# A change to a kernel

A Trainium2 kernel in Tile. Each change is traced through the code before it is run; then its result is given, and at the end why.

## The inputs

From the reference program:

~~~python
D_MODEL = 2048
BATCH = 1
SEQ = 256
DEPTH = 2
HEAD_DIM = 128
ROPE_THETA = 10000.0
BLOCK_Q = 128
EPS = 1e-6
NEG_INF = -1e30
A_HEADS = 8
A_KV_HEADS = 2
IDX_HEADS = 16
IDX_DIM = 128
IDX_TOPK = 256
CONV_CH = 1024
CONV_WIDTH = 31
C_HEADS = 8
N_BRANCH = 3
A_WIDTH = A_HEADS * HEAD_DIM
A_KV_WIDTH = A_KV_HEADS * HEAD_DIM
C_WIDTH = C_HEADS * HEAD_DIM
SPLITS = (A_WIDTH, A_KV_WIDTH, A_KV_WIDTH, A_WIDTH,
          IDX_HEADS * IDX_DIM, IDX_DIM, IDX_HEADS,
          2 * CONV_CH, CONV_CH,
          C_WIDTH, C_WIDTH, C_WIDTH, C_WIDTH,
          N_BRANCH * D_MODEL)
IN_WIDTH = sum(SPLITS)
kernel_name = "hybrid_dsa_conformer_stickbreak_block"
_drawn_inputs = setup_inputs
def setup_inputs(seed: int = 0) -> dict:
    key = jax.random.key(seed)
    ks = jax.random.split(key, 14)
    f32 = jnp.float32
    nrm = lambda k, shape, scale: jax.random.normal(k, shape, f32) * scale
    return {
        "x": nrm(ks[0], (BATCH, SEQ, D_MODEL), 1.0),
        "norm_w": 1.0 + nrm(ks[1], (DEPTH, D_MODEL), 0.02),
        "w_in": nrm(ks[2], (DEPTH, D_MODEL, IN_WIDTH), D_MODEL ** -0.5),
        "conv_w": nrm(ks[3], (DEPTH, CONV_WIDTH, 1, CONV_CH), CONV_WIDTH ** -0.5),
        "conv_b": nrm(ks[4], (DEPTH, CONV_CH), 0.01),
        "conv_ln_w": 1.0 + nrm(ks[5], (DEPTH, CONV_CH), 0.02),
        "conv_ln_b": nrm(ks[6], (DEPTH, CONV_CH), 0.01),
        "w_a_out": nrm(ks[7], (DEPTH, A_WIDTH, D_MODEL), A_WIDTH ** -0.5),
        "w_b_out": nrm(ks[8], (DEPTH, CONV_CH, D_MODEL), CONV_CH ** -0.5),
        "w_c_out": nrm(ks[9], (DEPTH, C_WIDTH, D_MODEL), C_WIDTH ** -0.5),
        "w_out": nrm(ks[10], (DEPTH, D_MODEL, D_MODEL), (2.0 * D_MODEL) ** -0.5),
        "final_norm_w": 1.0 + nrm(ks[11], (D_MODEL,), 0.02),
    }
def setup_inputs(seed=0):
    import zlib
    import numpy as np
    out = dict(_drawn_inputs(seed))
    spreads = {}
    factors = {'norm_w': 4.499, 'conv_b': 8.0, 'conv_ln_w': 8.0, 'conv_ln_b': 8.0, 'final_norm_w': 2.91}
    for name, (base, spread) in spreads.items():
        noise = np.random.default_rng([zlib.crc32(name.encode()), seed]).standard_normal(out[name].shape)
        drawn = base * np.exp(spread * noise) if base else spread * noise
        out[name] = __import__('jax').numpy.asarray(drawn.astype(out[name].dtype))
    for name, factor in factors.items():
        out[name] = (out[name] * factor).astype(out[name].dtype)
    return out
~~~

## The kernel

This version passes the check below. Parts that the changes do not touch are left out, as marked.

~~~python
from contextlib import ExitStack, nullcontext
from functools import partial
import concourse.bass as bass
import concourse.tile as tile
from concourse import mybir
from concourse._compat import with_exitstack
F32 = mybir.dt.float32
F32R = mybir.dt.float32r
U16 = mybir.dt.uint16
AF = mybir.ActivationFunctionType
ALU = mybir.AluOpType
AX = mybir.AxisListType
P = 128
S = 256
NT = S // P
D = 2048
KD = D // P
CW = 1024
KC = CW // P
DEPTH = 2
NH = 8
NIH = 16
TOPK = 64
TAPS = 31
PRE = 2
URGENT = 10 ** 6
EPS = 1e-6
NEG = -1e30
TAKEN = -3e38
RATES = (1.85, 1.85, 1.8, 1.9)
TURN = (8, 8)
EARLY = (4, 6)
LATE = (6, 6)
MERGED = ((3, 7), (3, 6), (3, 5))
FAST = ((2, 0), (0, 0), (0, 1))
SCALE = float(128 ** -0.5)
WI_SCALE = float(16 ** -0.5 * 128 ** -0.5)
O_QA, O_KA, O_VA, O_ZA = 0, 1024, 1280, 1536
O_QI, O_KI, O_WI = 2560, 4608, 4736
O_UA, O_UG, O_ZB = 4752, 5776, 6800
O_QC, O_KC, O_VC, O_ZC, O_G = 7824, 8848, 9872, 10896, 11920
P_CW, P_CB, P_LW, P_LB, P_END = 0, 248, 256, 264, 272
C_NW, C_X, C_ID, C_ONE, C_CB, C_SM, C_UP, C_COS, C_SIN, C_PR = (
    0, 32, 544, 672, 800, 1056, 1184, 1312, 1568, 1824)
C_END = C_PR + DEPTH * P_END
@with_exitstack
def trunk(ctx: ExitStack, tc: tile.TileContext, x, xt, w_in, w_a, w_b, w_c, w_out,
          fnw, consts, out):
    nc = tc.nc
    cp = ctx.enter_context(tc.tile_pool(name="consts", bufs=1))
    wp = ctx.enter_context(tc.tile_pool(name="weights", bufs=1))
    sp = ctx.enter_context(tc.tile_pool(name="slots", bufs=1))
    tp = ctx.enter_context(tc.tile_pool(name="temps", bufs=1))
    dp = ctx.enter_context(tc.tile_pool(name="scratch", bufs=1, space=bass.MemoryType.DRAM))
    ap = ctx.enter_context(tc.tile_pool(name="acc", bufs=2, space=bass.MemoryType.PSUM))
    mp = ctx.enter_context(tc.tile_pool(name="mm", bufs=2, space=bass.MemoryType.PSUM))
    cst = cp.tile([P, C_END], F32, name="cst")
    xin = x.rearrange("(t p) d -> p t d", p=P)
    first = [None]
    def queued():
        return tc.issue_after(first[0].ins) if first[0] is not None else nullcontext()
    idle = tp.tile([P, P], F32, tag="dg", bufs=1, name="idle")
    nc.vector.memset(idle, 0.0)
    eps = cp.tile([P, 1], F32, name="eps")
    nc.vector.memset(eps, EPS)
    ident = cst[:, C_ID:C_ID + P]
    upper = cst[:, C_UP:C_UP + P]
    ones = cst[:, C_ONE:C_ONE + P]
    upper_r, ones_r = (cp.tile([P, P], F32R, name=n) for n in ("upper_r", "ones_r"))
    def heads(a, n):
        return a.unsqueeze(1).to_broadcast([a.shape[0], n, a.shape[-1]])
# ... lines 72 to 76 left out
    uid = [0]
    def nm(s):
        uid[0] += 1
        return f"{s}_{uid[0]}"
    def slot(dt=F32):
        return sp.tile([P, KC, S], dt, tag="s8", bufs=12, name=nm("s8"))
    def big():
        return [slot(), slot()]
    def at(b, k):
        return b[k // KC][:, k % KC, :]
    def parts(n, own=()):
        own = list(own)
        return own + [slot(F32R).rearrange("p (k w) t -> p k w t", w=2) for _ in range(n // 4 - len(own))]
    def part(b, i, k, n=1, ts=slice(0, S)):
        return b[k // 4][:, k % 4:k % 4 + n, i, ts]
    def hi(b, k, n=1, ts=slice(0, S)):
        return part(b, 0, k, n, ts)
    def lo(b, k, n=1, ts=slice(0, S)):
        return part(b, 1, k, n, ts)
    def split_at(b, k, n, src, ts=slice(0, S)):
        split(hi(b, k, n, ts), lo(b, k, n, ts), src)
    def mm_tile():
        return mp.tile([P, 1024], F32, tag="mm", name=nm("mm"))
    def acc_tile():
        return ap.tile([P, 2, 512], F32, tag="acc", name=nm("acc"))
    def t4(dt=F32):
        return tp.tile([P, 1024], dt, tag="t4", bufs=8, name=nm("t4"))
    def ev():
        return tp.tile([P, 512], F32, tag="ev", bufs=3, name=nm("ev"))
    def small(w=16, bufs=8):
        return tp.tile([P, w], F32, tag=f"sm{w}", bufs=bufs, name=nm("sm"))
    waiting = []
    count = [0]
    stages = []
    def advance(e):
        try:
            e[1] = count[0] + next(e[0])
        except StopIteration:
            (stages if e in stages else turns).remove(e)
    turns = []
    def background(mm):
        for es in (turns, [e for e in stages if e[2]()][:wide[0]]):
            due = sorted((e for e in es if e[1] <= count[0]), key=lambda e: (e[3], e[1]))
            for e in due[:pace[0]]:
                with tc.issue_after(mm.ins), tc.issue_after(lows[0].ins), tc.issue_after(highs[0].ins):
                    advance(e)
    def settle():
        while turns:
            advance(turns[0])
    def words(slots):
        if slots:
            both = sp.tile([P, 4096], U16, tag="s8", bufs=12, name=nm("s8"))
            return both[:, :2048], both[:, 2048:]
        return tuple(tp.tile([P, 2048], U16, tag="t4", bufs=8, name=nm("t4")) for _ in range(2))
    def turn_in(src, dst, then=None, slots=True, turn=TURN, early=False):
        own, cols = words(slots)
        rows = own.rearrange("p (t w d) -> p t w d", t=NT, w=2)
        s16 = src.bitcast(U16).rearrange("p t (d w) -> p t d w", w=2)
        with tc.high_priority():
            for i in range(2):
                nc.scalar.copy(rows[:, :, i, :], s16[:, :, :, i])
        def steps():
            yield turn[0]
            with tc.high_priority() if turn in MERGED else nullcontext():
                for t in range(NT):
                    nc.sync.dma_start(cols.rearrange("p (g t) -> p g t", g=8)[:, :, t * P:(t + 1) * P],
                                      own[:, t * 1024:(t + 1) * 1024], transpose=True)
            yield turn[1]
            halves_ = cols.rearrange("p (w f t) -> p w f t", w=2, f=4)
            into = own.bitcast(F32).rearrange("p (f t) -> p f t", f=4) if dst is None else dst
            d16 = into.bitcast(U16).rearrange("p f (t w) -> p f t w", w=2)
            bound = turn == LATE or turn in MERGED
            with tc.issue_after(lows[0].ins) if bound else nullcontext(), tc.high_priority() if bound else nullcontext():
                nc.vector.tensor_copy(d16[:, :, :, 1], halves_[:, 1])
            with tc.issue_after(highs[0].ins) if bound else nullcontext(), tc.high_priority() if bound else nullcontext():
                (nc.vector.tensor_copy if early else nc.scalar.copy)(d16[:, :, :, 0], halves_[:, 0])
            more = None
            if dst is None:
                more = then(into, cols.bitcast(F32).rearrange("p (f t) -> p f t", f=4))
            elif then is not None:
                more = then()
            if hasattr(more, "send"):
                yield from more
        entry = [steps(), count[0], lambda: True, 0]
        turns.append(entry)
        advance(entry)
        return entry
    def start(gen, ready=lambda: True, rank=0):
        stages.append([gen, 0, ready, rank])
        return stages[-1]
    def finish():
        while stages:
            advance(stages[0])
    every = [1]
    pace = [1]
    wide = [2]
    sums = []
    def add_taps():
        while sums:
            sums.pop(0)()
    def drain(after):
        with tc.issue_after(after.ins):
            add_taps()
        if waiting and waiting[0][0] <= 0 and count[0] % every[0] == 0:
            with tc.issue_after(highs[0].ins):
                for f in waiting.pop(0)[1]:
                    f()
        for it in waiting:
            it[0] -= 1
    def flush():
        while waiting:
            for f in waiting.pop(0)[1]:
                f()
            add_taps()
        add_taps()
    newest = [None]
    landed = [None]
    lows = [None]
    highs = [None]
    def paced(dst, src):
        mark, copy = small(3, 12), small(5, 4)
        with tc.high_priority():
            nc.scalar.copy(mark, landed[0][:, 0, 0:3])
        seen = nc.gpsimd.tensor_copy(copy[:, :3], mark)
        with tc.issue_after(seen.ins):
            nc.gpsimd.dma_start(dst, src)
    def operands(shape):
        return tuple(wp.tile(shape, F32R, tag=t, bufs=3, name=nm(t)) for t in ("wh", "wl"))
    def load_unit(w, k0, kn, segs, dst=None):
        n = sum(c for _, c in segs)
        raw = wp.tile([P, kn, n], F32, tag="raw", bufs=6, name=nm("raw"))
        if dst is None:
            dst = operands([P, kn, n])
        count[0] += 1
        with tc.high_priority():
            o = 0
            for c0, c in segs:
                src = w[k0 * P:(k0 + kn) * P, c0:c0 + c].rearrange("(k p) c -> p k c", p=P)
                rows = slice(0, P)
                if count[0] == 2:
                    nc.scalar.dma_start(raw[:64, :, o:o + c], src[:64])
                    rows = slice(64, P)
                with queued():
                    dma = nc.sync.dma_start(raw[rows, :, o:o + c], src[rows])
                if count[0] <= 9:
                    first[0] = dma
                o += c
            if count[0] == 9:
                with queued():
                    first[0] = nc.sync.dma_start(cst[:, C_ID:], consts[:, C_ID:])
        return (raw, *dst)
    def high(u):
        with tc.high_priority():
            highs[0] = nc.scalar.copy(u[1], u[0])
        landed[0] = u[1].bitcast(F32)
    def low(u):
        with tc.high_priority():
            sub = nc.vector.tensor_sub(u[2], u[0], u[1].bitcast(F32))
        lows[0] = sub
        drain(sub)
    def unit(*args, **kw):
        u = load_unit(*args, **kw)
        high(u)
        low(u)
        return u[1:]
    def mult(o, lhsT, rhs, start, stop):
        newest[0] = nc.tensor.matmul(o, lhsT, rhs, start=start, stop=stop, skip_group_check=True)
        return newest[0]
    def chunk_T(w, c0, n, act, nk, t0=0):
        acc = acc_tile()
        nf = n // P
        nt = S - t0
        ku = min(8, 1024 // n)
        for k0 in range(0, nk, ku):
            wh, wl = unit(w, k0, ku, [(c0, n)])
            for k in range(ku):
                both = act[(k0 + k) // 4][:, (k0 + k) % 4, :, t0:]
                for f in range(nf):
                    mult(acc[:, f, :2 * nt].rearrange("p (w t) -> p w t", w=2), wh[:, k, f * P:(f + 1) * P],
                         both, k0 + k == 0, False)
            for k in range(ku):
                for f in range(nf):
                    mm = mult(acc[:, f, :nt], wl[:, k, f * P:(f + 1) * P], hi(act, k0 + k)[:, 0, t0:],
                              False, k0 + k == nk - 1)
            background(mm)
        return acc[:, :nf, :2 * nt]
    def total(acc, dst):
        with tc.high_priority():
            nt = acc.shape[2] // 2
            nc.scalar.copy(dst, acc[:, :, nt:])
            nc.vector.tensor_add(dst, acc[:, :, :nt], dst)
    def summed(acc):
        nf = acc.shape[1]
        v = ev()[:, :nf * acc.shape[2] // 2]
        v3 = v.rearrange("p (f t) -> p f t", f=nf)
        total(acc, v3)
        return v, v3
    def chunk_first(act, units):
        acc = acc_tile()
        for k0 in range(0, KD, 2):
            ks, between = units(k0)
# ... lines 278 to 280 left out
            for m, (n, (k, w_)) in enumerate(order):
                if m == len(ks) and between:
                    between()
                i, j = ((0, 0), (1, 0), (0, 1))[n]
                for t in range(NT):
                    mm = mult(acc[:, t, :], part(act, i, k)[:, 0, t * P:(t + 1) * P], w_[j],
                              k == 0 and n == 0, k == KD - 1 and n == 2)
            background(mm)
        return acc
    def token_products(accs, n, w_, act, k0, ku, nk, ts):
        for i, j in ((0, 0), (1, 0), (0, 1)):
            for t, acc in zip(ts, accs):
                for k in range(ku):
                    a = part(act, i, k0 + k, 1, slice(t * P, (t + 1) * P))[:, 0, :]
                    mm = mult(acc[:, :n], a, w_[j][:, k, :], k0 + k == 0 and i == 0 and j == 0,
                              k0 + k == nk - 1 and j == 1)
        return mm
    def chunk_steps(w, segs, act, nk, ku=2, whole=False):
        acc = acc_tile()
        n = sum(c for _, c in segs)
        accs = [acc[:, t, :] for t in range(NT)]
        for k0 in range(0, nk, ku):
            background(token_products(accs, n, unit(w, k0, ku, segs), act, k0, ku, nk, range(NT)))
            yield
        return acc if whole else accs
    def chunk_W(w, c0, act):
        acc = acc_tile()
        for k0 in range(0, KD, 2):
            background(token_products([acc[:, t, :] for t in range(NT)], 512, unit(w, k0, 2, [(c0, 512)]), act, k0, 2, KD,
                                      range(NT)))
        return acc
    def chunk_N(*args, **kw):
        steps = chunk_steps(*args, **kw)
        while True:
            try:
                next(steps)
            except StopIteration as e:
                return e.value
    def rsqrt_mean(ssum, n, buf=None):
        w_ = ssum.shape[-1]
        if buf is None:
            buf = small(8)[:, :4 * w_]
        if not isinstance(buf, tuple):
            buf = tuple(buf[:, i * w_:(i + 1) * w_] for i in range(4))
        r, m, a, b = buf
        with tc.high_priority(offset=URGENT):
            nc.scalar.activation(r, ssum, AF.Sqrt, scale=1.0 / n, bias=eps)
            nc.vector.tensor_scalar(m, ssum, 1.0 / n, EPS, op0=ALU.mult, op1=ALU.add)
            nc.vector.reciprocal(r, r)
            nc.vector.tensor_mul(a, r, r)
            nc.vector.scalar_tensor_tensor(b, m, -0.5, a, op0=ALU.mult, op1=ALU.mult)
            nc.vector.scalar_tensor_tensor(r, b, 1.5, r, op0=ALU.add, op1=ALU.mult)
        return r
    def warm_sqrt():
        d = small(1, 2)
        tc.keep_in_program_order(nc.scalar.activation(d, eps, AF.Sqrt))
    def diag_cols(r):
        dg = tp.tile([P, S], F32, tag="dg", bufs=1, name=nm("dg"))
        with tc.high_priority(offset=URGENT):
            for t in range(NT):
                nc.vector.tensor_scalar(dg[:, t * P:(t + 1) * P], ident, r[:, t:t + 1], None, op0=ALU.mult)
        return dg
    def split(h, l, src):
        nc.scalar.copy(h, src)
        nc.vector.tensor_sub(l, src, h.bitcast(F32))
    def pair(n):
        return tuple(tp.tile([P, n], F32R, tag=t, bufs=2, name=nm(t)) for t in ("ph", "pl"))
    def rope(acc, dst, halves=None):
        a, a3 = summed(acc)
        nh, nt = a3.shape[1:]
        dst = a3 if dst is None else dst
        sw = ev()[:, :nh * nt]
        with tc.high_priority():
            nc.scalar.copy(sw[0:64, :], a[64:128, :])
            nc.scalar.copy(sw[64:128, :], a[0:64, :])
            s3 = sw.rearrange("p (h t) -> p h t", h=nh)
            nc.vector.tensor_mul(dst, a3, cos2[:, :nh, S - nt:])
            nc.vector.tensor_mul(s3, s3, sin2[:, :nh, S - nt:])
            nc.vector.tensor_add(dst, dst, s3)
            if halves is not None:
                halves(dst)
    def complete(e):
        while e in stages or e in turns:
            advance(e)
    def gate_steps(c0, o, b, w, hx, done, park=None, slots=(True, True), turn=TURN, need=(), ks=(0, 4)):
        def gated(k, z, v):
            for e in need:
                complete(e)
            nc.scalar.activation(v, z, AF.Silu)
            yield 1
            nc.vector.scalar_tensor_tensor(z, v, 0.5, o[:, k:k + 4, :], op0=ALU.mult, op1=ALU.mult)
            yield 1
            if park is None:
                b.extend(parts(4))
                h_, l_ = hi(b, k, 4), lo(b, k, 4)
            else:
                h_, l_ = v.bitcast(F32R), z.bitcast(F32R)
            nc.scalar.copy(h_, z)
            yield 1
            nc.vector.tensor_sub(l_, z, h_.bitcast(F32))
            if park is not None:
                for i, v_ in enumerate((h_, l_)):
                    nc.gpsimd.dma_start(park[:, k:k + 4, i], v_)
        for k in ks:
            a = yield from chunk_steps(w, [(c0 + k * P, 512)], hx, KD, whole=True)
            done.append(turn_in(a, None, partial(gated, k), slots[k // 4], turn))
    def gate(*args, **kw):
        done = []
        for _ in gate_steps(*args, done, **kw):
            pass
        return done
# ... lines 392 to 406 left out
    def x_squares(xc, ssq, q, ts, offset=URGENT):
        n = xc[0].shape[-1]
        sq = ev()
        with tc.high_priority(offset=offset):
            for xt, t in zip(xc, ts):
                nc.scalar.activation(sq[:, :n], xt, AF.Square, accum_out=ssq[:, t, q:q + 1])
    def x_turn(xc, ps=None, k0=0, k1=4):
        if ps is None:
            ps = mm_tile().rearrange("p (k t) -> p k t", t=S)
        for kk in range(k0, k1):
            for i in range(NT):
                nc.tensor.transpose(ps[:, kk, i * P:(i + 1) * P], xc[:, i, kk * P:(kk + 1) * P], ident)
        return ps
    def x_parts(ps, xn, k, nw, n):
        xT, ux = xn
        xs = xT[k // KC][:, k % KC:k % KC + n, :]
        nc.vector.tensor_mul(xs, ps, nw[:, k:k + n].unsqueeze(2).to_broadcast([P, n, S]))
        split_at(ux, k, n, xs)
    def ssq_total(ssq):
        s = small(2)[:, :ssq.shape[1]]
        with tc.high_priority(offset=URGENT):
            nc.vector.reduce_sum(s, ssq, axis=AX.X)
        return s
    x1 = dp.tile([NT, P, D], F32, name="x1")
    parked = [dp.tile([P, KC, 2, S], F32R, name=f"parked{b}") for b in range(3)]
    gates = [dp.tile([NT, P, D], F32, name=f"gates{b}") for b in range(3)]
    xn = (big(), parts(KD))
    def load_x(k):
        with tc.high_priority(offset=URGENT), queued():
            dma = nc.sync.dma_start(xn[0][k // KC][:, k % KC:k % KC + 2, :], xt[:, k:k + 2, :])
        first[0] = dma
    with tc.high_priority(offset=URGENT):
        for c0, c1 in ((0, C_X + S), (C_X + S, C_ID)):
# ... lines 440 to 443 left out
    for layer in range(DEPTH):
# ... lines 445 to 449 left out
        rb = tp.tile([P, S], F32, tag="rb", bufs=1, name=nm("rb"))
        seg = [[(O_UG, 512)], [(O_UA, 512)]]
        with tc.manual_schedule(engines={nc.vector.engine}), ExitStack() as order:
            def x_pair(k, xT=xT, layer=layer):
                if layer == 0 and k == 0:
                    return cst[:, C_X:C_ID].rearrange("p (k t) -> p k t", k=2)
                return xT[k // KC][:, k % KC:k % KC + 2, :]
            def scale_x(i):
                k = i * 2
                xs = x_pair(k)
                if layer:
                    nc.vector.tensor_mul(xs, xs, heads(rb, 2))
                else:
                    for j in range(2):
                        nc.vector.scalar_tensor_tensor(xs[:, j, :], xs[:, j, :], nw[:, k + j:k + j + 1], rb,
                                                       op0=ALU.mult, op1=ALU.mult)
                nc.scalar.copy(hi(hx, k, 2), xs)
            def low_x(i):
                k = i * 2
                xs = x_pair(k)
                nc.vector.tensor_sub(lo(hx, k, 2), xs, hi(hx, k, 2).bitcast(F32))
            def spread(v):
                rps = mm_tile()
                with tc.high_priority(offset=URGENT), tc.issue_after(newest[0].ins):
                    nc.tensor.matmul(rps[:, :S], ones, v, start=True, stop=True)
                nc.scalar.copy(rb, rps[:, :S])
            def roots(v):
                rps = mm_tile()
                with tc.high_priority(offset=URGENT), tc.issue_after(newest[0].ins):
                    for t in range(NT):
                        nc.tensor.matmul(rps[:, t:t + 1], v[:, t * P:(t + 1) * P], ones[:, :1], start=True, stop=True)
                state["r"] = rsqrt_mean(rps[:, :NT], D)
                state["dg"] = diag_cols(state["r"])
# ... lines 483 to 500 left out
            def load(n=1):
                for _ in range(n):
                    if todo:
                        loaded.append(load_unit(w, *todo.pop(0)))
            def convert(n=1):
                for _ in range(n):
                    if loaded:
                        u = loaded.pop(0)
                        high(u)
                        low(u)
                        ready.append(u)
            def advance_units(k0):
                load()
                convert()
                return next_unit(k0), None
            def next_unit(k0):
                _, wh, wl = ready.pop(0)
                return [(k0 + k, (wh[:, k, :], wl[:, k, :])) for k in range(wh.shape[1])]
            state = {}
            def x_high(k):
                for j in range(k, k + 2):
                    nc.scalar.activation(hi(ux, j)[:, 0, :], x_pair(k)[:, j - k, :], AF.Copy, scale=nw[:, j:j + 1])
            def x_low(k):
                for j in range(k, k + 2):
                    nc.vector.scalar_tensor_tensor(lo(ux, j)[:, 0, :], x_pair(k)[:, j - k, :], nw[:, j:j + 1],
                                                   hi(ux, j)[:, 0, :].bitcast(F32), op0=ALU.mult, op1=ALU.subtract)
# ... lines 527 to 540 left out
            def step(k):
                x_high(k)
                high(loaded[0])
                x_low(k)
                for n in range(2 if k == 2 else 1):
                    if n:
                        high(loaded[0])
                    low(loaded[0])
                    ready.append(loaded.pop(0))
                for q in {4: (0,), 6: (2, 4), 8: (6,), 10: (8,), 12: (10, 12), 14: (14,)}.get(k, ()):
                    x_square(q)
# ... lines 552 to 569 left out
                    def between():
                        step(2)
                        load_x(6)
                        load()
# ... lines 574 to 586 left out
            def start_1(k0):
                if k0 == 2:
                    x_parts(x_turn(tail), xn, 12, nw, 4)
                if k0 == 14:
                    state["r"] = rsqrt_mean(ssq_total(ssq), D)
                    state["dg"] = diag_cols(state["r"])
                return advance_units(k0)
# ... lines 594 to 612 left out
        for j in range(2):
# ... lines 614 to 628 left out
            def begin(j=j, yT=yT, cv=cv, pr=pr):
                for q in reversed(range(TAPS)):
                    waiting.append([4, [partial(taps, yT, cv, pr, j * 4, q)]])
                    if q % 8 == 0:
                        waiting.append([4, []])
            turn_in(u, yT[:, j * 4:j * 4 + 4, :], begin, turn=(TURN, EARLY)[j == 0], early=True)
        qcT = slot()
# ... lines 636 to 647 left out
        def diag(b):
            return (b[:, :512].rearrange("p (h t) -> p h t", h=2)[:, :, 0:P],
                    b[:, 512:768].rearrange("p (h t) -> p h t", h=2))
# ... lines 651 to 703 left out
        pace[0], wide[0] = 2, 2
# ... lines 705 to 708 left out
        ki = tp.tile([P, 2 * S], F32R, tag="ki", bufs=1, name=nm("ki")).rearrange("p (i c t) -> p i c t", i=2, c=1)
# ... lines 710 to 724 left out
        def spin(q4):
            for h in range(0, 4, 2):
                a3 = q4[:, h:h + 2, :]
                yield 1
                s3 = ev().rearrange("p (h t) -> p h t", h=2)
                nc.scalar.copy(s3[0:64], a3[64:128])
                nc.scalar.copy(s3[64:128], a3[0:64])
                yield 1
                nc.vector.tensor_mul(a3, a3, cos2)
                nc.vector.tensor_mul(s3, s3, sin2)
                yield 1
                nc.vector.tensor_add(a3, a3, s3)
# ... lines 737 to 739 left out
        pace[0], wide[0], every[0] = 1, 4, 10 ** 6
# ... lines 741 to 769 left out
        def chosen(sc, bs, cb):
            for n in range(TOPK // 8):
                m8 = small(8)[-sc.shape[0]:]
                nc.vector.max(m8, sc)
                nc.vector.match_replace(sc, m8, sc, TAKEN)
                if n % 2:
                    yield 1
            nc.vector.tensor_scalar(bs, sc, -2e38, NEG, op0=ALU.is_gt, op1=ALU.mult)
            nc.vector.tensor_tensor(bs, bs, cb, op=ALU.min)
        def early(b, j):
            for _ in early_steps(b, j):
                pass
        three = ((0, 0), (0, 1), (1, 0))
        def index_near(qa2=qa2, ki=ki, wp_=wp_, bias=bias):
            cb = cst[:, C_CB + P:C_CB + S]
            sc = tp.tile([P, S], F32, tag="sc", bufs=2, name=nm("sc"))
            bs = tp.tile([P, S], F32, tag="bias", bufs=2, name=nm("bias"))
# ... lines 787 to 811 left out
        def index_far(qb2=qb2, ki=ki, wi=wi, bias=bias):
            cb = cst[:, C_CB:C_CB + S]
            sc = tp.tile([P, S], F32, tag="sc", bufs=2, name=nm("sc"))
            bs = tp.tile([P, S], F32, tag="bias", bufs=2, name=nm("bias"))
# ... lines 816 to 834 left out
        start(index_near())
        def early_steps(b, j):
            a = yield from chunk_steps(w, [(O_G + b * D + j * 512, 512)], hx, KD)
            sg_ = t4().rearrange("p (t d) -> p t d", t=NT)
            with tc.high_priority():
                for t in range(NT):
                    nc.scalar.activation(sg_[:, t, :], a[t], AF.Tanh, scale=0.5)
            nc.gpsimd.dma_start(gates[b][:, :, j * 512:(j + 1) * 512].rearrange("t p d -> p t d"), sg_)
        def attend(t, c, qaT=qaT, kaT=kaT, va=va, bias=bias):
# ... lines 844 to 870 left out
            for s in range(t + 1):
                    nc.sync.dma_start(cols.rearrange("p (g t) -> p g t", g=8)[:, :, s * P:(s + 1) * P],
                                      own[:, s * 1024:(s + 1) * 1024], transpose=True)
            yield 5
            c16 = cols.rearrange("p (w q s k) -> p w s q k", w=2, q=4, s=NT)
# ... lines 876 to 885 left out
            for s in range(t + 1):
                for i, (u, v) in enumerate(((va[0], ph), (va[0], pl), (va[1], ph))):
                    nc.tensor.matmul(po[:, :512], u[:, s, c * P:(c + 1) * P], v[:, s * 512:(s + 1) * 512],
                                     start=s == 0 and i == 0, stop=s == t and i == 2)
            nc.scalar.copy(qaT[:, c * 4:c * 4 + 4, ts_], po[:, :512].rearrange("p (h t) -> p h t", h=4))
        sparse = []
        for t in range(NT):
            for c in range(2):
                sparse.append(start(attend(t, c), lambda t=t, bias=bias: t in bias))
        def conv_norm(cv=cv, pr=pr):
            work = t4()
            ph_ = pair(512)[0]
            def fold(w_, first, second):
                w4 = w_.rearrange("p (c t) -> p c t", c=4)
                nc.vector.tensor_add(w4, first, second)
                nc.vector.tensor_add(w_[:, :512], w_[:, :512], w_[:, 512:])
                nc.vector.tensor_add(w_[:, :S], w_[:, :S], w_[:, S:2 * S])
                h, l = ph_[:, :S], ph_[:, S:2 * S]
                nc.scalar.activation(h, w_[:, :S], AF.Copy, scale=1.0 / CW)
                nc.vector.scalar_tensor_tensor(l, w_[:, :S], 1.0 / CW, h.bitcast(F32), op0=ALU.mult, op1=ALU.subtract)
            def means():
                ps = mm_tile()
                for i in range(2):
                    nc.tensor.matmul(ps[:, :S], ones_r, ph_[:, i * S:(i + 1) * S], start=i == 0, stop=i == 1)
                return ps
            fold(work, cv[:, :4, :], cv[:, 4:, :])
            yield 5
            ps = means()
            sq = [t4().rearrange("p (c t) -> p c t", c=4) for _ in range(2)]
            for i in range(2):
                cs = cv[:, i * 4:i * 4 + 4, :]
                nc.vector.tensor_sub(cs, cs, heads(ps[:, :S], 4))
                nc.scalar.activation(sq[i], cs, AF.Square)
                yield 1
            fold(work, *sq)
            yield 5
            vs = means()
            r = rsqrt_mean(vs[:, :S], 1, t4())
            for i in range(2):
                cs = cv[:, i * 4:i * 4 + 4, :]
                yield 1
                nc.vector.tensor_mul(cs, cs, heads(r, 4))
                yield 1
                for c in range(4):
                    cc = i * 4 + c
                    lw, lb = pr[:, P_LW + cc:P_LW + cc + 1], pr[:, P_LB + cc:P_LB + cc + 1]
                    nc.scalar.activation(cs[:, c, :], cs[:, c, :], AF.Silu, bias=lb, scale=lw)
        normed = start(conv_norm(), lambda: not waiting and not sums, 1)
        for j in range(4):
            pace[0] = 1 + j // 2
            early(1, j)
        mix = [slot(F32R).rearrange("p a b -> p (a b)").rearrange("p (k i t) -> p k i t", k=KC, i=2)
               for _ in range(4)]
        def mixtures():
            for h in range(2):
                f = []
                for u in range(2):
                    v = t4().rearrange("p (k t) -> p k t", k=4)
                    nc.vector.tensor_add(v, hx[2 * u + h][:, :, 0, :].bitcast(F32), hx[2 * u + h][:, :, 1, :].bitcast(F32))
                    f.append(v)
                (a11, a21), (a12, a22) = ((v[:, :, :P], v[:, :, P:]) for v in f)
                m1, m2 = (t4().rearrange("p (n k t) -> p n k t", n=2, k=4) for _ in range(2))
                yield 1
                for n, (o, x_, y_, op) in enumerate((
                        (m1[:, 0], a21, a22, ALU.subtract), (m1[:, 1], m1[:, 0], a11, ALU.subtract),
                        (m2[:, 0], a12, m1[:, 1], ALU.add), (m2[:, 1], a11, a21, ALU.subtract))):
                    nc.vector.tensor_tensor(o, x_, y_, op=op)
                    split(mix[n][:, 4 * h:4 * h + 4, 0, :], mix[n][:, 4 * h:4 * h + 4, 1, :], o)
                    yield 1
        start(mixtures(), rank=1)
        gated = {2: gate(O_ZC, qcT, [], w, hx, park=parked[2], slots=(True, False))}
        gated[0] = []
        za = gate_steps(O_ZA, qaT, [], w, hx, gated[0], park=parked[0], slots=(False, False), turn=LATE, need=sparse)
        for _ in range(KC):
            next(za)
        gb = []
        fast = FAST
        gated[1] = []
        zb = gate_steps(O_ZB, cv, gb, w, hx, gated[1], slots=(False, False), turn=LATE, need=[normed])
        flush()
        finish()
        pace[0], wide[0] = 1, 2
        mg = [v.rearrange("p a b -> p (a b)").rearrange("p (j t d) -> p j t d", j=2, t=NT) for v in big()]
        def turn(j, mg=mg):
            yield 3
            ps = mm_tile().rearrange("p (k t) -> p k t", t=S)
            for kk in range(4):
                for t in range(NT):
                    nc.tensor.transpose(ps[:, kk, t * P:(t + 1) * P], mg[j // 2][:, j % 2, t, kk * P:(kk + 1) * P],
                                        ident)
            mx[j], = parts(4)
            with tc.high_priority():
                split_at(mx, j * 4, 4, ps)
        mx = [None] * 4
        def turned(j, z, v):
            split_at(mx, j * 4, 4, z)
        back = []
        def unpark(b):
            for e in gated[b]:
                complete(e)
            g = parts(KC)
            back[:0] = [partial(paced, g[k // 4][:, k % 4], parked[b][:, k]) for k in range(KC)]
            return g
        kind = [0]
        def combine():
            kind[0] = 2
            yield from za
            yield from zb
            yield from early_steps(2, 2)
            for e in gated[1]:
                complete(e)
            gx = gb
            for n, b in enumerate((1, 2, 0)):
                if n == 1:
                    kind[0] = 3
                    gx = unpark(2)
                    yield from early_steps(2, 3)
                if n == 2:
                    gx = ahead
                kind[0] = min(n, 1)
                for j in range(4):
                    if n == 1 and j == 3:
                        ahead = unpark(0)
                    need = (b, j // 2) if (b, j // 2) in fast else None
                    if need != fast[-1]:
                        sg_ = t4().rearrange("p (t d) -> p t d", t=NT)
                        fetch(need, partial(paced, sg_, gates[b][:, :, j * 512:(j + 1) * 512].rearrange("t p d -> p t d")))
                    y = yield from chunk_steps((w_a, w_b, w_c)[b][layer], [(j * 512, 512)], gx, KC, whole=True)
                    if need == fast[-1]:
                        sg_ = fetch(need, lambda: kept_res[j % 2])
                    with tc.high_priority():
                        dst = mg[j // 2][:, j % 2]
                        if n == 0:
                            nc.vector.scalar_tensor_tensor(dst, sg_, 1.0, y, op0=ALU.add, op1=ALU.mult)
                        else:
                            nc.vector.scalar_tensor_tensor(sg_, sg_, 1.0, y, op0=ALU.add, op1=ALU.mult)
                            if n == 1:
                                nc.gpsimd.dma_start(dst, sg_, accum_op=ALU.add)
                            else:
                                nc.vector.tensor_add(dst, dst, sg_)
                    if n == 2 and j < 3:
                        mx[j], = parts(4)
                        turn_in(mg[j // 2][:, j % 2], None, partial(turned, j), False, MERGED[j])
                    elif n == 2:
                        start(turn(j))
        kept_res = []
        def fetch(need, f):
            while need is not None and any(g == need for g, _ in fast_):
                advance_fast()
            if need is not None and need != fast[-1]:
                while back:
                    back.pop(0)()
            return f()
        def mixed(n):
            return lambda i, k: mix[n][:, k, i, :]
        def plain(t, k0):
            return lambda i, k: part(hx, i, k0 + k, 1, slice(t * P, (t + 1) * P))[:, 0, :]
        def product(o, act, u, w_, onto=False):
            for n, (i, j) in enumerate(((0, 0), (1, 0), (0, 1))):
                for k in range(2):
                    mult(o, act(i, 2 * u + k), w_[j][:, k, :], u == 0 and n == 0 and k == 0 and not onto,
                         u == 3 and n == 2 and k == 1)
        def summands(a_, b_, op=ALU.add, dst=None):
            o = t4().rearrange("p (k c) -> p k c", k=2) if dst is None else dst
            with tc.high_priority(), tc.issue_after(lows[0].ins):
                nc.vector.tensor_tensor(o, a_, b_, op=op)
            return o
        def halves(src):
            u = (src, *operands([P, 2, 512]))
            high(u)
            low(u)
            return u[1:]
        def strassen(b, jj):
            c0 = O_G + b * D + jj * 1024
            kept = []
            pa, pb = mm_tile(), mm_tile()
            o1, o5, o6, o7 = pa[:, :512], pa[:, 512:], pb[:, :512], pb[:, 512:]
            def block(k0, c, u):
                return load_unit(w, k0 + 2 * u, 2, [(c0 + c, 512)], dst=(None, None))[0]
            def firsts(u):
                pair_ = block(0, 0, u), block(0, 512, u)
                return *pair_, summands(*pair_)
            b11, b12, s5 = firsts(0)
            yield 1
            for u in range(4):
                product(o1, plain(0, 0), u, halves(b11))
                yield 1
                product(o5, mixed(0), u, halves(s5))
                b22 = block(KC, 512, u)
                s6 = tp.tile([P, 1024], F32, tag=("ph", "pl")[u % 2], bufs=2, name=nm("s6")).rearrange(
                    "p (k c) -> p k c", k=2)
                summands(s5, b22, dst=s6)
                kept.append(s6)
                yield 2
                product(o6, mixed(1), u, halves(s6))
                s7 = summands(b12, b22)
                yield 2
                product(o7, mixed(3), u, halves(s7))
                if u < 3:
                    b11, b12, s5 = firsts(u + 1)
                yield 2
            res = [t4().rearrange("p (t d) -> p t d", t=NT) for _ in range(2)]
            c11, c21, c12, c22 = (r[:, t, :] for r in res for t in range(NT))
            with tc.high_priority():
                nc.scalar.copy(c11, o1)
                nc.vector.tensor_add(c21, o6, c11)
                nc.vector.tensor_add(c22, o7, c21)
                nc.vector.tensor_sub(c22, o5, c22)
                nc.scalar.activation(c22, c22, AF.Tanh, scale=0.5)
            yield 3
            for u in range(4):
                b21 = block(KC, 0, u)
                product(o1, plain(0, KC), u, halves(b21), True)
                s4 = summands(kept[u], b21, dst=kept[u])
                yield 1
                product(o7, plain(1, KC), u, halves(s4), True)
                yield 2
                product(o5, mixed(2), u, halves(block(KC, 512, u)), True)
                yield 1
            with tc.high_priority():
                nc.scalar.activation(c11, o1, AF.Tanh, scale=0.5)
                nc.vector.tensor_sub(c12, o5, c21)
                nc.vector.tensor_add(c21, o7, c21)
                nc.scalar.activation(c12, c12, AF.Tanh, scale=0.5)
                nc.scalar.activation(c21, c21, AF.Tanh, scale=0.5)
            if (b, jj) == fast[-1]:
                kept_res.extend(res)
                return
            for q in range(2):
                j = jj * 2 + q
                back.extend(partial(paced, gates[b][t, :, j * 512:(j + 1) * 512], res[q][:, t, :])
                            for t in range(NT))
            yield 3
        fast_ = [((b, jj), strassen(b, jj)) for b, jj in fast]
        def advance_fast():
            try:
                return next(fast_[0][1])
            except StopIteration:
                fast_.pop(0)
                return 0
        owed = 0
        for _ in combine():
            owed += RATES[kind[0]]
            for _ in range(2):
                if back:
                    back.pop(0)()
            while owed >= 0 and fast_:
                owed -= advance_fast()
        last = layer == DEPTH - 1
        warm_sqrt()
        if last:
            ssq = small(10).rearrange("p (t j) -> p t j", t=NT)
            xf = [slot(), slot()]
            xfr = [v.rearrange("p a b -> p (a b)") for v in xf]
            fw = slot()
            fwr = fw.rearrange("p a b -> p (a b)")
            nc.sync.dma_start(fwr, fnw.partition_broadcast(P))
        else:
            ssq = small(8).rearrange("p (t j) -> p t j", t=NT)
            xn = (big(), parts(KD))
        nwn = cst[:, C_NW + (DEPTH - 1) * KD:C_NW + DEPTH * KD]
        def residual(c0, n):
            xc = t4()[:, :NT * n].rearrange("p (t d) -> p t d", t=NT)
            if layer == 0:
                nc.sync.dma_start(xc, xin[:, :, c0:c0 + n])
            else:
                nc.sync.dma_start(xc, x1[:, :, c0:c0 + n].rearrange("t p d -> p t d"))
            return xc
        def emit_x(xc, accs, q, c0, ts):
# ... lines 1155 to 1158 left out
            if last:
                sq = ev()
                for t in ts:
                    with tc.high_priority(offset=URGENT):
                        nc.scalar.activation(sq[:, :n], xc[:, t, :], AF.Square, accum_out=ssq[:, t, q:q + 1])
                    nc.vector.tensor_mul(xfr[t][:, c0:c0 + n], xc[:, t, :], fwr[:, c0:c0 + n])
            else:
                x_squares([xc[:, t, :] for t in ts], ssq, q, ts)
                if q < 3:
                    turn_in(xc, None, lambda z, v: x_parts(z, xn, c0 // P, nwn, 4), False, MERGED[2])
        def store_x(xc, c0):
            if not last:
                n = xc.shape[-1]
                nc.scalar.dma_start(x1[:, :, c0:c0 + n].rearrange("t p d -> p t d"), xc)
        for q in range(3 if last else 4):
            c0 = q * 512
            tail = residual(c0, 512)
            a = chunk_N(w_out[layer], [(c0, 512)], mx, KD)
            emit_x(tail, a, q, c0, list(range(NT)))
            store_x(tail, c0)
        if not last:
            continue
        c0, n = 1536, 256
        xc = residual(c0, n)
        a = chunk_N(w_out[layer], [(c0, n)], mx, KD, ku=4)
        emit_x(xc, [v[:, :n] for v in a], 3, c0, list(range(NT)))
        c0, n = D - S, S
        xc = residual(c0, n)
        oh, ol = ([slot(F32R), slot(F32R)] for _ in range(2))
        for k0 in range(0, KD, 4):
            ks = slice(k0 % KC, k0 % KC + 4)
            unit(w_out[layer], k0, 4, [(c0, n)], dst=(oh[k0 // KC][:, ks, :], ol[k0 // KC][:, ks, :]))
        for t in range(NT):
            acc = acc_tile()[:, 0, :]
            for k0 in range(0, KD, KC):
                token_products([acc], n, (oh[k0 // KC], ol[k0 // KC]), mx, k0, KC, KD, [t])
            emit_x(xc, [acc[:, :n]], 4, c0, [t])
            r = rsqrt_mean(ssq_total(ssq[:, t:t + 1, :]), D)
            for j in range(4):
                js = slice(j * 512, (j + 1) * 512)
                with tc.high_priority(offset=URGENT):
                    if j % 2:
                        nc.scalar.mul(xfr[t][:, js], xfr[t][:, js], r)
                    else:
                        nc.vector.tensor_scalar(xfr[t][:, js], xfr[t][:, js], r, None, op0=ALU.mult)
                    nc.sync.dma_start(out[t * P:(t + 1) * P, js], xfr[t][:, js])
# ... lines 1205 to 1222 left out
def kernel(x, norm_w, w_in, conv_w, conv_b, conv_ln_w, conv_ln_b, w_a_out, w_b_out, w_c_out, w_out,
# ... lines 1224 to 1227 left out
    def col(a, k):
        return np.asarray(a).reshape(DEPTH, k, P).transpose(2, 0, 1)
# ... lines 1230 to 1239 left out
    for name, a in ins.items():
        a = np.ascontiguousarray(a)
        arrays[f"in_{name}_dram"] = a
        args.append(nc.dram_tensor(f"in_{name}_dram", a.shape, mybir.dt.from_np(a.dtype), kind="ExternalInput").ap())
    args.append(nc.dram_tensor("out_0_dram", (S, D), F32, kind="ExternalOutput").ap())
# ... lines 1245 to 1249 left out
~~~

## The check

Each version is built for the chip and then run in the instruction-level simulator with its race detector on. The run must end, and the outputs must be finite and agree with the reference within bounds. A version can fail by a data race, a semaphore race, a deadlock, NaN or inf, wrong values, a read of memory that it has not written, or a refusal by the build. The simulator fills memory that was never written with NaN and refuses most reads of bytes that still belong to an earlier tile. Tile gives a tile its slot at its first write; tiles of one tag take their slots in the order in which the code first writes them, while other ready work may be reordered; a deadlock over slots is found when the kernel is built.

## Change 1, to the kernel above

~~~diff
--- before.py
+++ after.py
@@ -27,12 +27,12 @@
 EPS = 1e-6
 NEG = -1e30
 TAKEN = -3e38
-RATES = (1.85, 1.85, 1.8, 1.9)
+RATES = (2.6, 2.6, 2.6, 2.6)
 TURN = (8, 8)
 EARLY = (4, 6)
 LATE = (6, 6)
 MERGED = ((3, 7), (3, 6), (3, 5))
-FAST = ((2, 0), (0, 0), (0, 1))
+FAST = ((2, 0), (2, 1), (0, 0), (0, 1))
 SCALE = float(128 ** -0.5)
 WI_SCALE = float(16 ** -0.5 * 128 ** -0.5)
 O_QA, O_KA, O_VA, O_ZA = 0, 1024, 1280, 1536
@@ -52,7 +52,7 @@
     sp = ctx.enter_context(tc.tile_pool(name="slots", bufs=1))
     tp = ctx.enter_context(tc.tile_pool(name="temps", bufs=1))
     dp = ctx.enter_context(tc.tile_pool(name="scratch", bufs=1, space=bass.MemoryType.DRAM))
-    ap = ctx.enter_context(tc.tile_pool(name="acc", bufs=2, space=bass.MemoryType.PSUM))
+    ap = ctx.enter_context(tc.tile_pool(name="acc", bufs=1, space=bass.MemoryType.PSUM))
     mp = ctx.enter_context(tc.tile_pool(name="mm", bufs=2, space=bass.MemoryType.PSUM))
     cst = cp.tile([P, C_END], F32, name="cst")
     xin = x.rearrange("(t p) d -> p t d", p=P)
@@ -97,8 +97,14 @@
         split(hi(b, k, n, ts), lo(b, k, n, ts), src)
     def mm_tile():
         return mp.tile([P, 1024], F32, tag="mm", name=nm("mm"))
+    turn_of = [0]
+    lent = [None]
     def acc_tile():
-        return ap.tile([P, 2, 512], F32, tag="acc", name=nm("acc"))
+        turn_of[0] = 1 - turn_of[0] if lent[0] is None else 1 - lent[0]
+        return ap.tile([P, 2, 512], F32, tag=("acc", "acd")[turn_of[0]], name=nm("acc"))
+    def lend():
+        lent[0] = 1 - turn_of[0]
+        return ap.tile([P, 2, 512], F32, tag=("acc", "acd")[lent[0]], name=nm("acc"))[:, 0, :]
     def t4(dt=F32):
         return tp.tile([P, 1024], dt, tag="t4", bufs=8, name=nm("t4"))
     def ev():
@@ -193,13 +199,13 @@
     landed = [None]
     lows = [None]
     highs = [None]
-    def paced(dst, src):
+    def paced(dst, src, **kw):
         mark, copy = small(3, 12), small(5, 4)
         with tc.high_priority():
             nc.scalar.copy(mark, landed[0][:, 0, 0:3])
         seen = nc.gpsimd.tensor_copy(copy[:, :3], mark)
         with tc.issue_after(seen.ins):
-            nc.gpsimd.dma_start(dst, src)
+            nc.gpsimd.dma_start(dst, src, **kw)
     def operands(shape):
         return tuple(wp.tile(shape, F32R, tag=t, bufs=3, name=nm(t)) for t in ("wh", "wl"))
     def load_unit(w, k0, kn, segs, dst=None):
@@ -301,7 +307,7 @@
         accs = [acc[:, t, :] for t in range(NT)]
         for k0 in range(0, nk, ku):
             background(token_products(accs, n, unit(w, k0, ku, segs), act, k0, ku, nk, range(NT)))
-            yield
+            yield k0 + ku == nk
         return acc if whole else accs
     def chunk_W(w, c0, act):
         acc = acc_tile()
@@ -931,7 +937,7 @@
                     lw, lb = pr[:, P_LW + cc:P_LW + cc + 1], pr[:, P_LB + cc:P_LB + cc + 1]
                     nc.scalar.activation(cs[:, c, :], cs[:, c, :], AF.Silu, bias=lb, scale=lw)
         normed = start(conv_norm(), lambda: not waiting and not sums, 1)
-        for j in range(4):
+        for j in range(2):
             pace[0] = 1 + j // 2
             early(1, j)
         mix = [slot(F32R).rearrange("p a b -> p (a b)").rearrange("p (k i t) -> p k i t", k=KC, i=2)
@@ -952,7 +958,7 @@
                     nc.vector.tensor_tensor(o, x_, y_, op=op)
                     split(mix[n][:, 4 * h:4 * h + 4, 0, :], mix[n][:, 4 * h:4 * h + 4, 1, :], o)
                     yield 1
-        start(mixtures(), rank=1)
+        mixing = start(mixtures(), rank=1)
         gated = {2: gate(O_ZC, qcT, [], w, hx, park=parked[2], slots=(True, False))}
         gated[0] = []
         za = gate_steps(O_ZA, qaT, [], w, hx, gated[0], park=parked[0], slots=(False, False), turn=LATE, need=sparse)
@@ -963,9 +969,7 @@
         gated[1] = []
         zb = gate_steps(O_ZB, cv, gb, w, hx, gated[1], slots=(False, False), turn=LATE, need=[normed])
         flush()
-        finish()
-        pace[0], wide[0] = 1, 2
-        mg = [v.rearrange("p a b -> p (a b)").rearrange("p (j t d) -> p j t d", j=2, t=NT) for v in big()]
+        mg = []
         def turn(j, mg=mg):
             yield 3
             ps = mm_tile().rearrange("p (k t) -> p k t", t=S)
@@ -989,9 +993,13 @@
         kind = [0]
         def combine():
             kind[0] = 2
+            yield from early_steps(1, 2)
+            yield from early_steps(1, 3)
             yield from za
+            finish()
+            pace[0], wide[0] = 1, 2
             yield from zb
-            yield from early_steps(2, 2)
+            mg.extend(v.rearrange("p a b -> p (a b)").rearrange("p (j t d) -> p j t d", j=2, t=NT) for v in big())
             for e in gated[1]:
                 complete(e)
             gx = gb
@@ -999,7 +1007,6 @@
                 if n == 1:
                     kind[0] = 3
                     gx = unpark(2)
-                    yield from early_steps(2, 3)
                 if n == 2:
                     gx = ahead
                 kind[0] = min(n, 1)
@@ -1059,7 +1066,10 @@
             c0 = O_G + b * D + jj * 1024
             kept = []
             pa, pb = mm_tile(), mm_tile()
-            o1, o5, o6, o7 = pa[:, :512], pa[:, 512:], pb[:, :512], pb[:, 512:]
+            o1, o7, o5, o6 = pa[:, :512], pa[:, 512:], pb[:, :512], pb[:, 512:]
+            o3 = lend()
+            def place(k0, c, u):
+                return w[(k0 + 2 * u) * P:(k0 + 2 * u + 2) * P, c0 + c:c0 + c + 512].rearrange("(k p) c -> p k c", p=P)
             def block(k0, c, u):
                 return load_unit(w, k0 + 2 * u, 2, [(c0 + c, 512)], dst=(None, None))[0]
             def firsts(u):
@@ -1075,11 +1085,14 @@
                 s6 = tp.tile([P, 1024], F32, tag=("ph", "pl")[u % 2], bufs=2, name=nm("s6")).rearrange(
                     "p (k c) -> p k c", k=2)
                 summands(s5, b22, dst=s6)
-                kept.append(s6)
                 yield 2
                 product(o6, mixed(1), u, halves(s6))
                 s7 = summands(b12, b22)
                 yield 2
+                product(o3, mixed(2), u, halves(b22))
+                kept.append(s6)
+                paced(s6, place(KC, 0, u), accum_op=ALU.add)
+                yield 1
                 product(o7, mixed(3), u, halves(s7))
                 if u < 3:
                     b11, b12, s5 = firsts(u + 1)
@@ -1089,24 +1102,21 @@
             with tc.high_priority():
                 nc.scalar.copy(c11, o1)
                 nc.vector.tensor_add(c21, o6, c11)
-                nc.vector.tensor_add(c22, o7, c21)
-                nc.vector.tensor_sub(c22, o5, c22)
+                nc.vector.tensor_sub(c12, o5, c21)
+                nc.vector.tensor_sub(c22, c12, o7)
+                nc.vector.tensor_add(c12, o3, c12)
                 nc.scalar.activation(c22, c22, AF.Tanh, scale=0.5)
+                nc.scalar.activation(c12, c12, AF.Tanh, scale=0.5)
+            lent[0] = None
             yield 3
             for u in range(4):
-                b21 = block(KC, 0, u)
-                product(o1, plain(0, KC), u, halves(b21), True)
-                s4 = summands(kept[u], b21, dst=kept[u])
-                yield 1
-                product(o7, plain(1, KC), u, halves(s4), True)
-                yield 2
-                product(o5, mixed(2), u, halves(block(KC, 512, u)), True)
+                product(o1, plain(0, KC), u, halves(block(KC, 0, u)), True)
+                yield 1
+                product(o7, plain(1, KC), u, halves(kept[u]), True)
                 yield 1
             with tc.high_priority():
                 nc.scalar.activation(c11, o1, AF.Tanh, scale=0.5)
-                nc.vector.tensor_sub(c12, o5, c21)
                 nc.vector.tensor_add(c21, o7, c21)
-                nc.scalar.activation(c12, c12, AF.Tanh, scale=0.5)
                 nc.scalar.activation(c21, c21, AF.Tanh, scale=0.5)
             if (b, jj) == fast[-1]:
                 kept_res.extend(res)
@@ -1124,13 +1134,16 @@
                 fast_.pop(0)
                 return 0
         owed = 0
-        for _ in combine():
+        for ends in combine():
             owed += RATES[kind[0]]
             for _ in range(2):
                 if back:
                     back.pop(0)()
-            while owed >= 0 and fast_:
-                owed -= advance_fast()
+            if not stages:
+                least = 2 if ends and lent[0] is not None else 0
+                while (owed >= 0 or least > 0) and fast_:
+                    least -= 1
+                    owed -= advance_fast()
         last = layer == DEPTH - 1
         warm_sqrt()
         if last:
~~~

### Trace

1. The hunks in order.
   - `RATES` rises to 2.6; `FAST` gains `(2, 1)`.
   - Pool `acc` goes to `bufs=1`.
   - `acc_tile` alternates tags `acc` and `acd`; `lend` hands one out as `o3`.
   - `paced` forwards keywords.
   - `chunk_steps` yields a flag.
   - The `early(1, j)` loop shrinks to j = 0, 1.
   - `mixing` names a stage entry.
   - `finish()` and the `mg` slots move into `combine`.
   - `combine` begins with `early_steps(1, 2)` and `early_steps(1, 3)`, and the `early_steps(2, …)` calls go.
   - `strassen` places o7 in `pa`, o5 and o6 in `pb`, and o3 in the lent tile. An accumulating DMA adds B21 into `s6`, and the evacuation is rewritten.
   - The driver loop advances `fast_` only without stages, with a minimum after chunk ends.

2. PSUM space. An `acc` tile is 2 × 512 × 4 = 4096 bytes, two banks. Tags `acc` and `acd` at one buffer each give 4 banks. `mm` is 1024 × 4 = 4096 bytes twice, 4 banks. The total is 8 of 8, which fits.

3. The new algebra. c11 holds o1, c21 = o6 + o1, c12 = o5 − c21, c22 = c12 − o7. The old form was c22 = o5 − (o7 + c21), the same value. Old C12 was o5 with the `mixed(2)` products over B22, minus c21. The new `tensor_add(c12, o3, c12)` takes o3 as exactly those products. The four values of u cover the same rows as before. `tensor_add` takes o3 from PSUM and c12 from SBUF, so it has a single PSUM input and is legal. In the second half, c21 is still o6 + o1 and gains o7, as before. The arithmetic agrees.

4. Accumulation flags. o1 and o7 reopen with `onto=True` after their first half. Does anything clear their banks in between? Each 512-column fp32 half is one bank, and the Trainium skill's page on PSUM says a starting matmul clears only its own bank. Moving o7 into `pa` keeps one product per bank. This closes.

5. The accumulating DMA. `paced(s6, place(KC, 0, u), accum_op=ALU.add)` is on gpsimd, which the Trainium skill's DMA page requires for accumulate. `s6` is written by `summands`, read by `halves(s6)`, then accumulated, then read by `halves(kept[u])`. All are accesses of one Tile tile, so each order is tracked. Source and tile are both `[P, 2, 512]` F32, with no cast. Closed.

6. `mg = []` with `def turn(j, mg=mg)` binds the list object. `mg.extend(...)` fills that object before n = 0 reads `mg[j // 2]`. Closed.

7. Does lending take a tile that is still unread in ordinary chunks? `lend` picks `1 - turn_of[0]`, the tag not used by the current chunk. With one chunk in progress, the other tag's tile has had its reader written: `turn_in` emits its copies at once, and `early_steps` emits its Tanh right after the chunk. While lent, `acc_tile` returns `1 - lent[0]`. That scheme assumes only one chunk has an unread accumulator.

8. Is that assumption true at the head of `combine`? The lines before it are:
   - `for _ in range(KC):` / `next(za)`, eight resumptions.
   - Inside, `a = yield from chunk_steps(w, [(c0 + k * P, 512)], hx, KD, whole=True)` with KD = 16 and ku = 2, so k0 = 0, 2, …, 14 gives eight yields.

   The first `next` creates `acc = acc_tile()` and issues unit k0 = 0. The fourth issues k0 = 6. The eighth issues k0 = 14 and stops at that yield. `return acc` has not run, so `done.append(turn_in(a, ...))` has not emitted its copies. Call this tile A and its tag p. A is fully written and unread.

9. Before the change, the next thing in `combine` was `yield from za`, so its first act was `turn_in(a, …)`. Now come `yield from early_steps(1, 2)` and `yield from early_steps(1, 3)`. With `lent[0]` None:
   - `early_steps(1, 2)`: `turn_of[0] = 1 - turn_of[0]` gives 1 − p. Its tile B has the other tag, and its Tanh reads follow its eighth unit.
   - `early_steps(1, 3)`: `turn_of[0]` becomes p. Its tile C has A's tag, and that tag has one buffer.

   C's first write is the start matmul at k0 = 0. It needs A's slot, so it waits for every accessor of A, including the copies written later in the code.

10. Can those later copies run first by reordering? They are `nc.scalar.copy(rows[:, :, i, :], s16[:, :, :, i])`, at high priority, and A's data is ready. Their destination is `own, cols = words(slots)`. `za` was built with `slots=(False, False)`, and `slots[k // 4]` at k = 0 is False. So `own` is a tile of tag `t4`, first written by these copies.
    `early_steps(1, 3)` has `sg_ = t4()`, first written by `nc.scalar.activation(sg_[:, t, :], a[t], AF.Tanh, scale=0.5)`. That Tanh is earlier in the code than the copies, and tiles of one tag are first written in code order. The first write of `own` must therefore follow the first write of this `sg_`.

11. The chain closes:
    - the copies of A wait for `sg_` of `early_steps(1, 3)` to be first written (`t4` order);
    - that Tanh reads C, so it waits for C's matmuls;
    - C's first matmul waits for A's slot (tag p, one buffer);
    - A's slot waits for the copies of A.

    The eight `t4` buffers do not help, since the obstacle is order and not the count. Priority does not help either.

12. Could the parity differ? Between the eighth `next(za)` and `combine`, the printed lines create the `zb` generator without running it. They then call `flush()`, which runs queued taps, and build closures. `background` advances stages during the early units. The printed ones (`conv_norm`, `mixtures`) use `mm_tile`. `attend` and the index stages are partly left out and are not guessed at.

13. Could `strassen` start inside `early_steps(1, 2)` if all stages had ended? The driver tests `if not stages`, and the removed `finish()` no longer empties the list beforehand. If it did start, `lend` would return `1 - turn_of[0]` = p, which is A's tag again. `early_steps(1, 3)` would then use B's tag. But `product(o3, mixed(2), u, halves(b22))` would wait for A while holding a `wh` and a `wl` tile for each u. Four such pairs exceed `bufs=3`, and later units need those tags before A's copies are reached. That branch also heads for a slot cycle, though less directly.

14. Remaining place: `ahead = unpark(0)` at n = 1, j = 3. Since `(2, 1)` is now in `FAST`, `fetch` drains `back` there, so eight loads into two new `s8` slots are emitted before the chunk that still reads `gx`. Four `hx`, four `mix`, two `mg` and two `gx` slots fill 12. Is there a cycle through the accumulating DMA on gpsimd? The last `s6` add and its use lie 1 + 2 + 3 + 7 = 13 steps apart. Three trips at 2.6 give 7.8, so both rarely fall inside the window. No certain fault arises here.

15. Weighing. The arithmetic, space and DMA legality hold. The slot cycle of step 11 rests on printed lines and arises in layer 0, at the head of `combine`. It is a cycle over slots, so the build should find it before anything runs. The forecast is a deadlock; the reservation is the hidden stages and how strictly the `t4` order binds.

Verdict before the run: it deadlocks (chance of passing: 8 in 100).

### Result

The version deadlocked.

~~~text
DeadlockException: Deadlock detected!
Tile wh_845_4958 (needed by I-4961, InstTensorCopy from kernel.py::236) is waiting for a slot of tag 'wh' of pool 'weights' (bufs=3); all of that tag's slots are held by wh_832_4887, wh_837_4912, wh_840_4935.
Tile acc_830_4885 (needed by I-4892, InstMatmult from kernel.py::249) is waiting for a slot of tag 'acc' of pool 'acc' (bufs=1); all of that tag's slots are held by acc_773_4541.
Tile raw_878_5117 (needed by I-5120, InstDMACopy from kernel.py::226) is waiting for a slot of tag 'raw' of pool 'weights' (bufs=6); all of that tag's slots are held by raw_844_4957, raw_850_4986, raw_854_5012, raw_861_5036, raw_865_5062, raw_872_5092.
If the tiles on a line above must be live at the same time, raise bufs= for their tag or give some of them another tag.
  line 1258, in kernel: with tile.TileContext(nc) as tc:
~~~

## Trying a fix

Step 11 found it. `acc_773` is the tile that `next(za)` leaves unread, and `acc_830` is that of `early_steps(1, 3)`, whose matmuls keep `wh_832`, `wh_837` and `wh_840`; `wh_845` and `raw_878` queue behind. The chunk opened ahead must be the one `combine` resumes first.

~~~diff
--- before.py
+++ after.py
@@ -963,6 +963,7 @@
         gated[0] = []
         za = gate_steps(O_ZA, qaT, [], w, hx, gated[0], park=parked[0], slots=(False, False), turn=LATE, need=sparse)
+        opened = early_steps(1, 2)
         for _ in range(KC):
-            next(za)
+            next(opened)
         gb = []
         fast = FAST
@@ -994,5 +995,5 @@
         def combine():
             kind[0] = 2
-            yield from early_steps(1, 2)
+            yield from opened
             yield from early_steps(1, 3)
             yield from za
~~~

Eight resumptions finish the matmuls of `early_steps(1, 2)`. `combine` resumes that generator first, so its Tanh reads precede `early_steps(1, 3)`, and `za` opens its first tile only afterwards. One unread accumulator remains at any time. Unit counts and the place of `flush()` stay. The risk is a hidden second fault: stages now overlap the gate chunks on eight `t4` buffers, and step 14's drained loads may block the Pool queue. Both keep the odds near even. Chance of passing: 52 in 100.

The patched version passed the check.

The run confirms that the swapped order builds and gives right values, though the patched version was not run on a chip. It does not prove each hunk alone or test step 14's window under other rates. The patch cures the fault and keeps the change; only the head start of `za`'s first chunk is given up. "One unread accumulator remains at any time" is false: `lend` keeps `o3` unread beside a running chunk. No other place needs mending.

## Why change 1 failed

The rule is that a tile's last reader must be able to run before the first write of the later tile that needs its slot. That reader may not wait for anything that needs the later tile; here it waits through the order of its destination's own tag. The one buffer for each tag comes from the change to pool `acc`, and the `t4` order from Tile's rule on first writes. The message names no `t4` tile, so that link is likely.

Before the change, `combine` resumed `za` first, and the single tag had two buffers. The order of resumption and the one buffer for each tag decide together: `early_steps(1, 3)` takes the tag of the accumulator tile that `za` leaves unread.

On a chip. The build stops while the instructions are being ordered, so no program exists and nothing reaches a chip.

The trace in hindsight. Steps 8 to 11 decided it, and they hold. One remark in step 12 is false by the printed code: `mixtures` takes only `t4` tiles and no `mm_tile`, and of the two stages named there only `conv_norm` calls `mm_tile`. The slip does not matter, since neither takes an accumulator tile. The result settles which chunk meets the occupied tag: the spacing of the names shows a `chunk_steps` tile, so step 13's branch did not bring this failure about. Step 12 left the stages in the omitted lines open. Step 14's lines stand in the patched version, which passed.

To carry over. When a generator is advanced by hand to its last yield and work is put before its resumption, check whether that work opens a tile that needs the slot of the unread accumulator, which the next tile of its tag does with one buffer, and with more buffers only when all of that tag's slots are held. Then check whether the delayed reader can still run first, or waits for that work, for instance because its destination tile comes later in the order of its own tag.
